# A change to a kernel

A Trainium2 kernel in raw Bass. Each change is traced through the code before it is run; then its result is given, and at the end why.

## The inputs

From the reference program:

~~~python
D_MODEL = 1024
BATCH = 1
SEQ = 512
DEPTH = 2
DEC_BATCH = 1
DEC_SEQ = 64
PAST_LEN = 256
CHUNK = 64
EPS = 1e-6
ROPE_THETA = 10000.0
D_FF = 2816
NEG = -1e30
MLP_CHUNK = 128
A_GROUPS = 4
A_GDIM = 64
A_WIDTH = A_GROUPS * A_GDIM
B_HEADS = 8
B_KV_HEADS = 2
B_HEAD_DIM = 64
B_GROUP = B_HEADS // B_KV_HEADS
B_Q = B_HEADS * B_HEAD_DIM
B_KV = B_KV_HEADS * B_HEAD_DIM
WINDOW = 128
C_HEADS = 4
C_Q_LORA = 384
C_KV_LORA = 128
C_NOPE = 64
C_ROPE = 32
C_V = 64
MLA_Q_BLOCK = 128
SPLIT_SIZES = (A_WIDTH, A_WIDTH, B_Q, B_KV, B_KV, C_Q_LORA, C_KV_LORA, C_ROPE)
D_IN = sum(SPLIT_SIZES)
D_MIX = A_WIDTH + B_Q + C_HEADS * C_V
kernel_name = "hymba_chunk_stream_encoder_step"
_drawn_inputs = setup_inputs
def setup_inputs(seed: int = 0) -> dict:
    key = jax.random.key(seed)
    ks = iter(jax.random.split(key, 32))
    def nrm(shape, scale):
        return jax.random.normal(next(ks), shape, jnp.float32) * scale
    def gain(shape):
        return 1.0 + nrm(shape, 0.02)
    swa_c = min(WINDOW, PAST_LEN)
    return {
        "x_prompt": nrm((BATCH, SEQ, D_MODEL), 1.0),
        "x_sample": nrm((DEC_BATCH, DEC_SEQ, D_MODEL), 1.0),
        "cache_swa_k": nrm((DEPTH, DEC_BATCH, swa_c, B_KV_HEADS, B_HEAD_DIM), 1.0),
        "cache_swa_v": nrm((DEPTH, DEC_BATCH, swa_c, B_KV_HEADS, B_HEAD_DIM), 1.0),
        "cache_mla_ckv": nrm((DEPTH, DEC_BATCH, PAST_LEN, C_KV_LORA), 1.0),
        "cache_mla_kpe": nrm((DEPTH, DEC_BATCH, PAST_LEN, C_ROPE), 1.0),
        "norm_ffn1": gain((DEPTH, D_MODEL)),
        "w1_gate": nrm((DEPTH, D_MODEL, D_FF), D_MODEL ** -0.5),
        "w1_up": nrm((DEPTH, D_MODEL, D_FF), D_MODEL ** -0.5),
        "w1_down": nrm((DEPTH, D_FF, D_MODEL), D_FF ** -0.5),
        "norm_mix": gain((DEPTH, D_MODEL)),
        "w_in": nrm((DEPTH, D_MODEL, D_IN), D_MODEL ** -0.5),
        "cm_w_s": nrm((DEPTH, A_GROUPS, MLP_CHUNK, MLP_CHUNK), MLP_CHUNK ** -0.5),
        "cm_b": 1.0 + nrm((DEPTH, A_GROUPS, MLP_CHUNK), 0.1),
        "swa_sink": nrm((DEPTH, B_HEADS), 0.5),
        "mla_norm_q": gain((DEPTH, C_Q_LORA)),
        "mla_w_uq": nrm((DEPTH, C_Q_LORA, C_HEADS * (C_NOPE + C_ROPE)), C_Q_LORA ** -0.5),
        "mla_w_uk": nrm((DEPTH, C_HEADS, C_KV_LORA, C_NOPE), C_KV_LORA ** -0.5),
        "mla_w_uv": nrm((DEPTH, C_HEADS, C_KV_LORA, C_V), C_KV_LORA ** -0.5),
        "mla_norm_kv": gain((DEPTH, C_KV_LORA)),
        "w_out": nrm((DEPTH, D_MIX, D_MODEL), D_MIX ** -0.5),
        "norm_ffn2": gain((DEPTH, D_MODEL)),
        "w2_gate": nrm((DEPTH, D_MODEL, D_FF), D_MODEL ** -0.5),
        "w2_up": nrm((DEPTH, D_MODEL, D_FF), D_MODEL ** -0.5),
        "w2_down": nrm((DEPTH, D_FF, D_MODEL), D_FF ** -0.5),
        "norm_final": gain((D_MODEL,)),
    }
def setup_inputs(seed=0):
    import zlib
    import numpy as np
    out = dict(_drawn_inputs(seed))
    spreads = {}
    factors = {'norm_ffn1': 4.591,
     'swa_sink': 64.0,
     'mla_norm_q': 8.0,
     'mla_norm_kv': 2.875,
     'norm_ffn2': 5.832,
     'norm_final': 7.832,
     'cache_swa_k': 4.142,
     'cache_swa_v': 3.46,
     'cache_mla_ckv': 6.667,
     'cache_mla_kpe': 8.0,
     'cm_b': 4.206}
    for name, (base, spread) in spreads.items():
        noise = np.random.default_rng([zlib.crc32(name.encode()), seed]).standard_normal(out[name].shape)
        drawn = base * np.exp(spread * noise) if base else spread * noise
        out[name] = __import__('jax').numpy.asarray(drawn.astype(out[name].dtype))
    for name, factor in factors.items():
        out[name] = (out[name] * factor).astype(out[name].dtype)
    return out
~~~

## The kernel

This version passes the check below. Parts that the changes do not touch are left out, as marked.

~~~python
from contextlib import ExitStack
import concourse.bass as bass
import numpy as np
from concourse import mybir
F32 = mybir.dt.float32
F32R = mybir.dt.float32r
ACT = mybir.ActivationFunctionType
ALU = mybir.AluOpType
AX_X = mybir.AxisListType.X
P = 128
D_MODEL, D_FF, DEPTH = 1024, 2816, 2
SEQ, DEC = 512, 64
NT = SEQ + DEC
HALF = NT // 2
QUARTER_T = NT // 4
KD = D_MODEL // P
# ... lines 17 to 22 left out
C_HEADS, C_Q, C_KV, C_NOPE, C_ROPE, C_V = 4, 384, 128, 64, 32, 64
# ... lines 24 to 55 left out
EVEN_K, ODD_K = slice(BLOCK_K, BLOCK_K + KD, 2), slice(BLOCK_K + 1, BLOCK_K + KD, 2)
# ... lines 57 to 111 left out
MIX = [t.partition("@")[0] for t in PLAN]
# ... lines 113 to 203 left out
def before_in_pair(step):
    at = MIX.index(step)
    return last_in_pair(MIX[:at], psum_pair(step))
# ... lines 207 to 211 left out
    prior = before_in_pair(step)
    scalar, vector = [], []
    if prior is not None:
        for engine, name in evacuated(prior):
# ... lines 216 to 232 left out
        "tv": lambda: ["z:v.0"],
        "tk": lambda: ["rot:k.2"],
        "rkv": lambda: ["tckv.1"],
        "tkpe": lambda: ["rot:kpe.2"],
        "tva": lambda: [f"z:va{arg}.0"],
        "a": lambda: ["tw.0"],
        "qp": lambda: ["z:cq2.1"],
        "qn": lambda: ["z:cq2.1"],
        "S": lambda: ["rot:k.2"] + [f"rot:q{2 * swa_unit(arg)[1] + e}.2" for e in range(2)],
        "MS": lambda: ["rot:qp.2", "rot:kpe.2", f"qn:{mla_unit(arg)[1]}.0"],
        "T": lambda: [vector_ops(f"E:{arg}")[-1]],
        "MT": lambda: [vector_ops(f"ME:{arg}")[-1]],
        "A": lambda: ["a:0.3", "a:1.3"],
        "B": lambda: [f"O:{n}.0" for n in range(UNITS)],
    }.get(kind, list)()
    return scalar, vector
# ... lines 249 to 254 stand in the diff
        def at(name, shape, dtype, offset):
            return nc.alloc_sbuf_tensor_at(name, shape, dtype, offset=offset)
        def sb(name, shape, dtype=F32):
            return ctx.enter_context(nc.sbuf_tensor(name, shape, dtype))
        U = NT * 4
        ACT_BYTES, X_BYTES, TEMP_BYTES = 2 * KF * U, 2 * KD * U, 2 * U
        RING_BYTES = RING * SLOT * 4
        arena_len = ACT_BYTES + X_BYTES + TEMP_BYTES + RAW * SLOT * 4 + 2 * RING_BYTES
        arena0 = (nc.sbuf_base + 31) // 32 * 32
        sb("arena", [P, arena_len // 4])
        act0, x0, temp0 = arena0, arena0 + ACT_BYTES, arena0 + ACT_BYTES + X_BYTES
        h = sb("h", [P, KD, NT])
        raw0 = temp0 + TEMP_BYTES
        high0 = raw0 + RAW * SLOT * 4
        low0 = high0 + RING_BYTES
        raw = [at(f"raw{r}", [P, SLOT], F32, raw0 + r * SLOT * 4) for r in range(RAW)]
        wh = [at(f"w_high{r}", [P, SLOT], F32R, high0 + r * SLOT * 4) for r in range(RING)]
# ... lines 272 to 276 left out
        wl = [at(f"w_low{r}", [P, SLOT], F32R, low0 + r * SLOT * 4) for r in range(RING)]
# ... lines 278 to 280 left out
        ident = sb("ident", [P, P])
# ... lines 282 to 285 left out
        gains = sb("gains", [P, N_GAINS])
# ... lines 287 to 302 left out
        xh = at("x_high", [P, KD, NT], F32R, x0)
        xl = at("x_low", [P, KD, NT], F32R, x0 + KD * U)
        fh = at("hidden_high", [P, KF, NT], F32R, act0 + KF * U)
        fl = at("hidden_low", [P, KF, NT], F32R, act0)
        hid = at("hidden", [P, KF, NT], F32, act0)
        UNIT = 7 * HALF * 4
        unit_at = [x0, x0 + 2 * UNIT, act0 + 22 * U, act0 + 22 * U + 2 * UNIT]
        tr = [at(f"t_parts{g}", [P, 2, 2, 7, HALF], F32R, unit_at[2 * g]) for g in range(2)]
        tf = [at(f"t_full{g}", [P, 2, 2, 7, HALF], F32, unit_at[2 * g]) for g in range(2)]
        acc = [at(f"outputs{b}", [P, 8, HALF], F32, (act0 + 36 * U, x0 + 4 * UNIT)[b]) for b in range(2)]
        b12 = at("b12", [P, KP, 2, HALF], F32R, act0 + 9 * U)
        x_even = at("x_even", [P, KP, HALF], F32, act0 + 2 * U)
        x_odd = at("x_odd", [P, KP, 2, HALF], F32, act0 + 4 * U)
        set_raw = [at("set_raw0", [P, KP, 2, 2 * P], F32, raw0), at("set_raw1", [P, KP, 2, 2 * P], F32, act0 + 40 * U)]
        ch = at("chunk_high", [P, 8, KP, P], F32R, high0)
        cl = at("chunk_low", [P, 8, KP, P], F32R, low0)
        cf = at("chunk_sum", [P, 8, KP, P], F32, low0)
        td = at("down_parts", [P, 4, 2, 3, HALF], F32R, x0)
        tdf = at("down_full", [P, 4, 2, 3, HALF], F32, x0)
        down_raw = at("down_raw", [P, 4, 2, 2 * P], F32, x0 + 4 * 2 * 3 * HALF * 4)
        down_acc = at("down_sums", [P, 5, HALF], F32, x0 + 4 * 2 * 3 * HALF * 4 + 4 * 2 * 2 * P * 4)
        y_in = at("y_in", [P, KD, NT], F32, x0)
        cursor = [act0]
        def mix(name, shape, dtype=F32):
            t = at(name, shape, dtype, cursor[0])
            cursor[0] += (int(np.prod(shape[1:])) * 4 + 31) // 32 * 32
# ... lines 329 to 340 left out
        cursor[0] += U
        cqh = at("cq_high", [P, KQ, NT], F32R, cq_at)
        cql = at("cq_low", [P, KQ, NT], F32R, cq_at + KQ * U)
# ... lines 344 to 347 left out
        ws = at("w_s", [P, A_GROUPS, P], F32, pT0_at)
        ck = at("cache_k", [P, P], F32, pT0_at + 3072)
        ckpe4 = at("cache_kpe4", [P, 2, 4, C_ROPE], F32, pT0_at + 4096)
# ... lines 351 to 365 left out
        q_scale = mix("q_scale", [P, 5])
        neg_q_scale = mix("neg_q_scale", [P, 5])
        assert cursor[0] <= x0, cursor[0] - x0
        work = at("work", [P, NT], F32, temp0)
        zr = [sq_tmp, at("z_swapped1", [P, NT], F32, temp0 + U)]
        squares = [at(f"square{m}", [P, NT], F32, act0 + (2 * KD + m) * U) for m in range(6)] + [sq_tmp, at("square7", [P, NT], F32, x0 + 4 * UNIT + 2 * HALF * 4)]
        cursor[0] = x0
        KEYS = PAST + NT
        knT = [mix(f"k_nopeT{j}", [P, KEYS]) for j in range(2)]
        qnT = [mix(f"q_nopeT{j}", [P, NT]) for j in range(2)]
        qpT = mix("q_peT", [P, NT])
        kpeT = mix("kpeT", [P, NT])
        kpe_rep = mix("kpe_rep", [P, NT])
        rot32 = mix("rot32", [P, P])
        cos32 = mix("cos32", [P, NT])
        sin32 = mix("sin32", [P, NT])
        vc_tok = mix("vc_tok", [P, 7, C_HEADS * C_V])
# ... lines 383 to 389 stand in the diff
            return ps[p][:, :, 0:HALF]
        def two(t):
            return t.rearrange("p (a n) -> p a n", a=2)
        def flat(p):
            return ps[p][:, :, :].rearrange("p a n -> p (a n)")
        def sem(name):
            return ctx.enter_context(nc.semaphore(name))
        waits_passed = sem("waits_passed")
        raw_loaded = [sem(f"raw_loaded{r}") for r in range(RAW)]
# ... lines 399 to 404 stand in the diff
        const_made, gains_T, gains_ready = sem("const_made"), sem("gains_transposed"), sem("gains_ready")
        xT_done = sem("xT_done")
        h_ready, xh_ready, x_ready = sem("h_ready"), sem("xh_ready"), sem("x_ready")
        sq_folded = sem("sq_folded")
        sq_made, sq_added = sem("sq_made"), sem("sq_added")
        sum_done, root_done, rms_ready = sem("sum_done"), sem("root_done"), sem("rms_ready")
        g_scaled, silu_done, prod_ready = sem("g_scaled"), sem("silu_done"), sem("prod_ready")
        set_in = [sem(f"set_in{b}") for b in range(2)]
        chunk_high, chunk_sum, chunk_used = sem("chunk_high"), sem("chunk_sum"), sem("chunk_used")
        low_by_dve, low_by_pool = sem("low_by_dve"), sem("low_by_pool")
        left_made, out_made = sem("left_made"), sem("out_made")
        b12_high, b12_ready = sem("b12_high"), sem("b12_ready")
        t_even, t_odd, t_sum = sem("t_even"), sem("t_odd"), sem("t_sum")
        t_high = [sem(f"t_high{n}") for n in range(4)]
        t_ready = [sem(f"t_ready{n}") for n in range(7)]
        fh_ready, f_ready = sem("hidden_high_ready"), sem("hidden_ready")
        c_part_done = sem("c_part_done")
# ... lines 422 to 438 left out
        def slot_done(eng, layer, s, ahead=0):
            eng.wait_ge(slot_used, layer * SLOTS + ahead + (RING + s + 1))
        def pe_did(eng, layer, name):
            if name in SLOT_ENDS:
                slot_done(eng, layer, SLOT_ENDS[name])
            else:
                eng.wait_ge(pe_step, layer * len(PE_STEPS) + (PE_STEPS.index(name) + 1))
        def act_did(eng, layer, name):
            eng.wait_ge(act_step, layer * len(ACT_STEPS) + (ACT_STEPS.index(name) + 1))
        def dve_did(eng, layer, name):
            eng.wait_ge(dve_step, layer * len(DVE_STEPS) + (DVE_STEPS.index(name) + 1))
        def updates(layer, phase):
            return KD + layer * (3 * KD) + KD * phase
        MIX_IN_FIRST = 16 * 17
        N_MIX_IN = MIX_IN_FIRST + 16 * 3
        N_STORES = 9
        block = ctx.enter_context(nc.Block())
# ... lines 456 to 467 stand in the diff
                for r in (0, C_ROPE):
                    sp.dma_start(rep32[r:r + C_ROPE, :], a["const"][4, 0:C_ROPE]).then_inc(consts_in, 16)
            def into(s, layer, ahead, pairs):
                sp.wait_ge(low_ready, layer * SLOTS + ahead + (s + 1))
                stand_alone(sp)
                assert len(pairs) == slot_dmas(s)
                for dst, src in pairs:
                    sp.dma_start(dst, src).then_inc(raw_loaded[s % RAW], 16)
            def tiles(s, n, k0=0):
                return raw[s % RAW][:, k0 * P:(k0 + n) * P].rearrange("p (k c) -> p k c", c=P)
            def gate_up(layer, w, w_up, w_gate):
                def load(i, b):
                    cols = slice(i * 2 * P, (i + 1) * 2 * P) if isinstance(i, int) else bass.ds(i * (2 * P), 2 * P)
                    src = (w_up, w_gate)[b][layer].rearrange("(k p) n -> p k n", p=P)[:, :, cols]
                    stand_alone(sp)
                    sp.dma_start(set_raw[b][:, :, :, :].rearrange("p q e c -> p (q e) c"), src).then_inc(set_in[b], 16)
                sp.wait_ge(low_ready, layer * SLOTS + ((F1D, F2D)[w] + RAW))
# ... lines 485 to 499 left out
                else:
                    sp.wait_ge(h_ready, updates(layer, 1) + 1)
# ... lines 502 to 659 left out
        def _(pool):
# ... lines 661 to 663 left out
            def low(layer, s, ahead):
                pool.wait_ge(high_ready, layer * SLOTS + ahead + (s + 1))
                if s == KEY_SLOT:
# ... lines 667 to 669 left out
                    uq = slice(2 * KD * C_ROPE, 2 * KD * C_ROPE + KQ * P)
# ... lines 671 to 679 left out
            def plain_lows(layer, w, b):
                q = set_number(layer, w, 0, b)
                for n in range(2):
# ... lines 683 to 692 left out
                    js = slice(4 * b + 2 * n, 4 * b + 2 * n + 2)
# ... lines 694 to 708 left out
        def _(act):
            def high(layer, s, ahead=0):
# ... lines 711 to 713 left out
                if s == KEY_SLOT:
                    nc.scalar.activation(key_columns(wh[s % RING])[0], raw_keys(s), ACT.Copy).then_inc(key_high, 1)
                    nc.scalar.activation(wh[s % RING][:, 2 * KD * C_ROPE:2 * KD * C_ROPE + KQ * P], raw[s % RAW][:, KD * C_ROPE:KD * C_ROPE + KQ * P],
                                         ACT.Copy).then_inc(high_ready, 1)
                    return
                nc.scalar.activation(wh[s % RING][:, 0:n], raw[s % RAW][:, raw_from(s):raw_from(s) + n], ACT.Copy).then_inc(high_ready, 1)
            def gain_at(col):
                return gains[:, col:col + 1] if isinstance(col, int) else gains[:, bass.ds(col, 1)]
            def square(m, count):
                act.wait_ge(h_ready, count + (m + 1))
                nc.scalar.activation(squares[m][:, :], h[:, m, :], ACT.Square).then_inc(sq_made, 1)
            def square_in_turn(m, count, added):
                act.wait_ge(h_ready, count + (m + 1))
# ... lines 727 to 729 left out
            def absorb(m, count, gain_col):
                act.wait_ge(h_ready, count + (m + 1))
                nc.scalar.activation(xh[:, m, :], h[:, m, :], ACT.Copy, scale=gain_at(gain_col + m)).then_inc(xh_ready, 1)
            def even(ph, p, count, gain_col):
                act.wait_ge(h_ready, count + (2 * p + 1))
                nc.scalar.activation(tf[p // 2][:, seat(p), 1, B11, :], h[:, 2 * p, 0:HALF], ACT.Copy, scale=gain_at(gain_col + 2 * p)).then_inc(t_even, 1)
                act.wait_ge(t_even, ph * KP + (p + 1))
                nc.scalar.activation(tr[p // 2][:, seat(p), 0, B11, :], tf[p // 2][:, seat(p), 1, B11, :], ACT.Copy).then_inc(t_high[0], 1)
            def even_combined(ph, p):
                act.wait_ge(t_sum, ph * (4 * KP) + (4 * p + 1))
                nc.scalar.activation(tr[p // 2][:, seat(p), 0, T1, :], tf[p // 2][:, seat(p), 1, T1, :], ACT.Copy).then_inc(t_high[2], 1)
            def odd(ph, p, count, gain_col):
                act.wait_ge(h_ready, count + (2 * p + 2))
                nc.scalar.activation(tf[p // 2][:, seat(p), 1, B21:T1, :], two(h[:, 2 * p + 1, :]), ACT.Copy, scale=gain_at(gain_col + 2 * p + 1)).then_inc(t_odd, 1)
                act.wait_ge(t_odd, ph * KP + (p + 1))
                nc.scalar.activation(tr[p // 2][:, seat(p), 0, B21:T1, :], tf[p // 2][:, seat(p), 1, B21:T1, :], ACT.Copy).then_inc(t_high[1], 1)
            def combined(ph, p):
                act.wait_ge(t_sum, ph * (4 * KP) + (4 * p + 4))
                nc.scalar.activation(tr[p // 2][:, seat(p), 0, T2:, :], tf[p // 2][:, seat(p), 1, T2:, :], ACT.Copy).then_inc(t_high[3], 1)
            def chunk(q, b, j):
# ... lines 750 to 755 left out
                nc.scalar.activation(ch[:, j], src, ACT.Copy).then_inc(chunk_high, 1)
# ... lines 757 to 759 left out
            def keep_scale(ph, part, pair, half):
                act.wait_ge(scale_made, 2 * ph + part + 1)
                nc.scalar.activation(rms[:, part * HALF:(part + 1) * HALF], ps[pair][:, half, 0:HALF], ACT.Copy).then_inc(rms_spread, 1)
            def gate_up(layer, w, base_slot, slot_free):
# ... lines 764 to 769 left out
                def during(i, b):
# ... lines 771 to 779 left out
                    nc.scalar.activation(acc[b][:, P1, :], ps[ALONE][:, b, 0:HALF], ACT.Copy).then_inc(left_made, 1)
# ... lines 781 to 813 left out
                plain_tiles(layer, w, layer * KD + (G_FFN1, G_FFN2)[w], updates(layer, (-1, 1)[w]), slot_free)
# ... lines 815 to 821 left out
            def split_hidden(ph, k):
                act.wait_ge(prod_ready, ph * KF + (k + 1))
                stand_alone(act)
                nc.scalar.activation(fh[:, k, :], hid[:, k, :], ACT.Copy).then_inc(fh_ready, 1)
            def block_high(ph, t):
# ... lines 827 to 837 left out
                nc.scalar.activation(dst, src, ACT.Copy).then_inc(dt_high, 1)
            def down_chunk(ph, g, j):
# ... lines 840 to 846 left out
                nc.scalar.activation(ch[:, down_unit(g, j)], src, ACT.Copy).then_inc(d_high, 1)
            def down(layer, w, base_slot, tail):
# ... lines 849 to 864 left out
                for g in range(4):
# ... lines 866 to 869 left out
                    if g in (1, 2):
                        act.wait_ge(h_ready, updates(layer, 2 * w) + 2 * g)
# ... lines 872 to 874 left out
                    nc.scalar.activation(down_acc[:, 4, :], ps[ALONE][:, 0, 0:HALF], ACT.Copy).then_inc(d_left, 1)
# ... lines 876 to 904 left out
            def down_to_mixing(layer):
                def tail():
                    for m in range(KD):
                        absorb(m, updates(layer, 0), layer * KD + G_MIX)
# ... lines 909 to 926 left out
            def plain_chunks(q, b, n):
# ... lines 928 to 932 left out
                nc.scalar.activation(ch[:, 4 * b + 2 * n:4 * b + 2 * n + 2], src, ACT.Copy).then_inc(chunk_high, (3, 4)[n])
            def opening(ph, q, count, gain_col, ahead, free, chunk_after=1):
                for p in range(KP):
                    act.wait_ge(h_ready, count + (2 * p + 1))
                    for half, (dst, signal) in enumerate(((tr[p // 2][:, seat(p), 0, B11, :], t_high[0]), (b12[:, p, 0, :], b12_high))):
                        nc.scalar.activation(dst, h[:, 2 * p, half * HALF:(half + 1) * HALF], ACT.Copy, scale=gain_at(gain_col + 2 * p)).then_inc(signal, 1)
                    ahead(2 * p)
                    act.wait_ge(h_ready, count + (2 * p + 2))
                    nc.scalar.activation(tr[p // 2][:, seat(p), 0, B21:T1, :], two(h[:, 2 * p + 1, :]), ACT.Copy, scale=gain_at(gain_col + 2 * p + 1)).then_inc(t_high[1], 1)
# ... lines 942 to 948 left out
            def plain_tiles(layer, w, gain_col, count, free):
                ph, q = 2 * layer + w, set_number(layer, w, 0, 0)
                def full(p):
                    nc.scalar.activation(x_even[:, p, :], h[:, 2 * p, 0:HALF], ACT.Copy, scale=gain_at(gain_col + 2 * p)).then_inc(t_even, 1)
                    nc.scalar.activation(x_odd[:, p], two(h[:, 2 * p + 1, :]), ACT.Copy, scale=gain_at(gain_col + 2 * p + 1)).then_inc(t_odd, 1)
                def keep_up(n):
                    act.wait_ge(chunk_used, 7 * q + (3, 7)[n])
                    nc.scalar.activation(acc[0][:, 2 * n:2 * n + 2, :], halves(n), ACT.Copy).then_inc(left_made, 1)
                def combined_of(p):
                    even_combined(ph, p)
                    combined(ph, p)
                full(0)
                full(1)
                free(2)
                plain_chunks(q + 1, 1, 0)
                keep_up(0)
                combined_of(0)
# ... lines 966 to 971 stand in the diff
                keep_up(1)
                combined_of(2)
                keep_scale(ph, 0, FIRST, 0)
                keep_scale(ph, 1, FIRST, 1)
                combined_of(3)
                chunk(q + 2, 0, A11)
                chunk(q + 2, 0, A12)
                for j in (S1, S2):
                    chunk(q + 2, 0, j)
                for j in (S3, S4):
                    chunk(q + 2, 0, j)
                act.wait_ge(chunk_used, 7 * q + 14)
                chunk(q + 2, 0, A22)
            def mixing(layer):
                def did(name):
                    pe_did(act, layer, name)
                def emit(ins, name):
# ... lines 989 to 992 left out
                def copy(out, src, name, **kw):
                    emit(nc.scalar.activation(out, src, ACT.Copy, **kw), name)
# ... lines 995 to 998 left out
                for step in MIX:
# ... lines 1000 to 1014 left out
                    if kind == "z":
                        dve_did(act, layer, f"{step}.0")
                        if arg == "ckv":
                            emit(nc.scalar.activation(sq_sum[:, :], ckvT[:, :], ACT.Square), "z:ckv.0")
                            copy(ckvT[:, :], ckvT[:, :], "z:ckv.1", scale=gains[:, bass.ds(layer + G_KV, 1)])
                        else:
# ... lines 1021 to 1024 left out
                            copy(cqh[:, c, :], src[:, :], f"{step}.1", scale=gains[:, bass.ds(layer * KQ + (G_Q + c), 1)])
# ... lines 1026 to 1060 left out
                    elif kind == "sumq":
                        dve_did(act, layer, "sumx.1")
                        for n, (src, width) in enumerate(((squares_tok, C_KV), (ps[p][:, 0, 0:5], C_Q))):
                            emit(nc.scalar.activation(roots[:, 5 * n:5 * n + 4], src[:, 0:4], ACT.Sqrt, bias=eps[:, 0:1],
                                                      scale=D_MODEL / width), f"{step}.{2 * n}")
                            emit(nc.scalar.activation(roots[0:DEC, 5 * n + 4:5 * n + 5], src[0:DEC, 4:5], ACT.Sqrt, bias=eps[0:DEC, 0:1],
                                                      scale=D_MODEL / width), f"{step}.{2 * n + 1}")
# ... lines 1068 to 1102 left out
                        copy(mh[:, 2 + 2 * jj:4 + 2 * jj, t0:t0 + nq], ps[p][:, 0, 0:2 * nq].rearrange("p (j n) -> p j n", j=2), f"{step}.0")
                    elif kind == "vc":
                        if arg == 0:
                            copy(vc_tok[:, 0:4, :], flat(p).rearrange("p (t c) -> p t c", t=4), "vc:0.0")
                        else:
                            copy(vc_tok[:, 4:6, :], ps[p][:, 0, :].rearrange("p (t c) -> p t c", t=2), "vc:1.0")
                            copy(vc_tok[0:DEC, 6, :], ps[p][0:DEC, 1, 0:C_HEADS * C_V], "vc:1.1")
                    elif kind == "MO":
                        i, pair, t0, nq, keys = mla_unit(arg)
                        copy(mh[:, 6 + pair, t0:t0 + nq], ps[p][:, 0, 0:nq], f"{step}.0")
                assert emitted[0] == len(ACT_STEPS)
            for f in range(4):
                c = slice(f * (D_MODEL // 4), (f + 1) * (D_MODEL // 4))
                act.dma_start(x_tok[:, 0:4, c], a["x_prompt"][0].rearrange("(t p) d -> p t d", p=P)[:, :, c]).then_inc(x_in[f], 16)
            def x_copy(m):
                act.wait_ge(xT_done, m + 1)
                nc.scalar.activation(h[:, m, :], flat(X_PAIR[m])[:, 0:NT], ACT.Copy).then_inc(h_by_act, 1)
# ... lines 1120 to 1128 stand in the diff
            for layer in range(DEPTH):
                gate_up(layer, 0, F1D, (lambda r: slot_done(act, layer - 1, F2D + 12 + r)) if layer else (lambda r: None))
                down_to_mixing(layer)
                mixing(layer)
                act.wait_ge(mix_stored, (layer + 1) * (16 * N_STORES))
                opening(2 * layer + 1, set_number(layer, 1, 0, 0), updates(layer, 1), layer * KD + G_FFN2,
                        lambda m: None, lambda r: slot_done(act, layer, CC - 2 + r))
                gate_up(layer, 1, F2D, lambda r: slot_done(act, layer, CC - 2 + r))
                down_to_gate_up(layer)
            last = updates(DEPTH, 0)
            def last_square(half):
                part = slice(half * HALF, (half + 1) * HALF)
                act.wait_ge(last_h, half + 1)
                if half == 0:
                    act.wait_ge(sq_added, 2 * KD * DEPTH)
                nc.scalar.activation(sq_tmp[:, part], h[:, KD - 1, part], ACT.Square).then_inc(sq_made, 1)
            def y_half(t):
                t0, n = TILES[t]
                act.wait_ge(y_done, t + 1)
                nc.scalar.activation(y_tok[0:n, t, 0:512], ps[t % 4][0:n, 0, :], ACT.Copy, scale=root_tok[0:n, t:t + 1]).then_inc(y_left, 1)
# ... lines 1149 to 1163 left out
        def _(pe):
# ... lines 1165 to 1177 left out
            def tile_w(s, k, off=0):
                c = slice(off + k * P, off + (k + 1) * P)
# ... lines 1180 to 1186 left out
            def gate_up(layer, w, x_count):
                ph = 2 * layer + w
                def one_set(i, b):
# ... lines 1190 to 1193 left out
                    for j in range(7):
# ... lines 1195 to 1199 left out
                        if opens and (b == 0 and j in (A11, A12, S1, S4)):
                            pe.wait_ge(h_ready, x_count + {A11: 5, A12: 6, S1: 7, S4: 8}[j])
# ... lines 1202 to 1232 left out
                def spread_quarters(part, pair, half):
                    pe.wait_ge(rms_ready, 3 * layer + 2 * w + 1)
                    for n in range(2):
                        g, col = 2 * part + n, n * QUARTER_T
                        mm = nc.tensor.matmul(ps[pair][:, half, col:col + QUARTER_T], ident[:, 32 * g:32 * g + 1].broadcast_to([P, P]),
# ... lines 1238 to 1251 left out
                def first_tiles():
                    for n, p in ((0, 0), (None, 6), (None, 7), (0, 1), (1, 0), (1, 1), (0, 2), (1, 2), (0, 3), (1, 3)):
                        if n is None:
                            x_transposes(p)
# ... lines 1256 to 1266 left out
                            mm.then_inc(chunk_used, (3, 4)[n])
                def plain_tile(b, n):
                    q = set_number(layer, w, 0, b)
                    pe.wait_ge(h_ready, x_count + (5 + 2 * b + n))
                    if b == 0 and n == 0:
                        pe.wait_ge(plain_low, 3 * plain_before(layer, w) + 1)
                    elif b == 1:
                        pe.wait_ge(plain_low, 3 * plain_before(layer, w) + n + 2)
                    else:
                        pe.wait_ge(low_by_pool, 2 * q + (n + 1))
                    arrival = b == 0 and n == 0
                    order = [(e, p) for p in range(KP) for e in range(2)] if arrival else [(e, p) for e in range(2) for p in range(KP)]
                    for at_k, (e, p) in enumerate(order):
                            if arrival:
                                for signal, count in ((t_ready[B21], ph * KP),) if e else ((t_ready[B11], ph * KP), (b12_ready, plain_before(layer, w) * KP)):
                                    pe.wait_ge(signal, count + (p + 1))
                            mm = tile_part(b, n, at_k, e, p)
# ... lines 1284 to 1289 stand in the diff
                    plain_tile(0, 1)
                pe.wait_ge(sq_folded, KP * (ph + 1))
                pe.wait_ge(h_ready, x_count + KD)
                sum_quarters(3, 0, squares[::2])
                plain_tile(1, 0)
                pe.wait_ge(root_done, 2 * ph + 2)
                pe.wait_ge(left_made, set_number(layer, w, 0, 0) + 2)
                for part in range(2):
                    spread_quarters(part, FIRST, part)
                plain_tile(1, 1)
                one_set(1, 0)
                one_set(1, 1)
                with pe.Fori(2, MP) as i:
                    for b in range(2):
                        one_set(i, b)
            def release(mm):
                mm.then_inc(slot_used, 1)
            def down(layer, w, base_slot, phase, between=None):
# ... lines 1308 to 1337 left out
                def block_set(g):
                    n = down_set(ph, g)
                    for j in range(7):
# ... lines 1341 to 1350 left out
                        elif j == S1:
                            if g < 3:
                                pe.wait_ge(h_part, H_PARTS * ph + g + 3)
                            else:
                                pe.wait_ge(h_ready, updates(layer, phase) + 6)
# ... lines 1356 to 1386 left out
            def mixing(layer):
                s = ZIN
                for step in MIX:
# ... lines 1390 to 1425 left out
                    elif kind == "rkv":
                        for t, (t0, n) in enumerate(TILES):
                            dst = ps[p][:, 0, t * P:(t + 1) * P] if t < 4 else ps[p][:, 1, 0:n]
                            mm = nc.tensor.transpose(dst, ckv_tok[0:n, t, :], ident[0:n, 0:n])
                    elif kind == "tw":
                        if step == min(("tw", "tc"), key=MIX.index):
                            pe.wait_ge(mix_in, layer * N_MIX_IN + MIX_IN_FIRST)
                        for g in range(A_GROUPS):
                            mm = nc.tensor.transpose(ps[p][:, 1, g * P:(g + 1) * P], ws[:, g, :], ident[:, :])
                    elif kind == "tc":
                        if step == min(("tw", "tc"), key=MIX.index):
                            pe.wait_ge(mix_in, layer * N_MIX_IN + MIX_IN_FIRST)
                        nc.tensor.transpose(ps[p][:, 0, 0:P], ck[:, :], ident[:, :])
                        for b in range(2):
                            nc.tensor.transpose(ps[p][:, 0, (1 + b) * P:(2 + b) * P], cckv[:, b, :], ident[:, :])
                        for b in range(2):
                            mm = nc.tensor.transpose(ps[p][:, 1, b * P:(b + 1) * P], ckpe4[:, b, :, :].rearrange("p c r -> p (c r)"), ident[:, :])
# ... lines 1443 to 1451 left out
                    elif kind in ("tv", "tckv", "tkpe", "tva"):
                        rows = C_ROPE if kind == "tkpe" else P
                        src = {"tv": vT, "tckv": ckvT, "tkpe": kpeT, "tva": zs[1 - arg] if kind == "tva" else None}[kind]
                        stand_alone(pe)
                        for t, (t0, n) in enumerate(TILES):
                            dst = ps[p][0:n, 0, t * rows:(t + 1) * rows] if t < 4 else ps[p][0:n, 1, 0:rows]
                            mm = nc.tensor.transpose(dst, src[0:rows, t0:t0 + n], ident[0:rows, 0:rows])
                    elif kind == "tk":
                        nc.tensor.transpose(ps[p][:, 0, 0:P], kT[:, 3 * P:4 * P], ident[:, :])
                        mm = nc.tensor.transpose(ps[p][0:DEC, 1, 0:P], kT[:, SEQ:NT], ident[:, :])
                    elif kind == "a":
                        for t, (_, n) in enumerate(TILES):
                            for g in (2 * arg, 2 * arg + 1):
                                r = 64 * (g % 2)
                                c = slice(g * A_GDIM, (g + 1) * A_GDIM)
# ... lines 1467 to 1477 left out
                    elif kind == "S":
# ... lines 1479 to 1481 left out
                        for e in range(2):
                            for held, at0, n, col in runs:
                                for g in range(2):
                                    r = slice(64 * g, 64 * g + 64)
                                    mm = nc.tensor.matmul(ps[p][0:nq, g, e * 256 + col:e * 256 + col + n], qT[2 * jj + e][r, t0:t0 + nq], held[r, at0:at0 + n], start=True, stop=True)
                    elif kind == "MS":
                        i, pair, t0, nq, keys = mla_unit(arg)
                        W = sum(n for _, n in keys)
                        for j in range(2):
                            r = slice(64 * j, 64 * j + 64)
                            nc.tensor.matmul(ps[p][0:nq, j, 0:W], qnT[pair][r, t0:t0 + nq], knT[pair][r, SEQ:KEYS] if i == 4 else knT[pair][r, 0:W],
                                             start=True, stop=False)
                        for k_pe, at0, col, n in ((ckpeT, 0, 0, PAST), (kpeT, SEQ, PAST, DEC)) if i == 4 else ((kpeT, 0, 0, W),):
                            for j in range(2):
                                r = slice(32 * (2 * pair + j), 32 * (2 * pair + j) + 32)
                                mm = nc.tensor.matmul(ps[p][0:nq, j, col:col + n], qpT[r, t0:t0 + nq], k_pe[r, at0:at0 + n],
                                                      start=False, stop=col + n == W)
                    elif kind in ("T", "MT"):
# ... lines 1500 to 1503 left out
                        for k, (tile, n) in enumerate(keys):
                            for j in range(heads):
                                mm = nc.tensor.transpose(flat(p)[0:n, k * w + j * nq:k * w + (j + 1) * nq],
                                                         probs[0:nq, j * wide + k * P:j * wide + k * P + n], ident[0:nq, 0:nq])
                    elif kind == "O":
                        i, jj, t0, nq, keys = swa_unit(arg)
                        for k, (tile, n) in enumerate(keys):
                            for g in range(2):
                                r = slice(64 * g, 64 * g + 64)
# ... lines 1513 to 1515 left out
                    elif kind == "vc":
                        stand_alone(pe)
                        for n, t in enumerate(((0, 1, 2, 3), (4, 5, 6))[arg]):
                            keys = ckvT[:, t * P:(t + 1) * P] if t < 4 else cT[:, (t - 3) * P:(t - 2) * P] if t < 6 else ckvT[:, SEQ:NT]
                            rows = DEC if t == 6 else P
                            mm = nc.tensor.matmul(flat(p)[0:rows, n * 256:(n + 1) * 256], keys, wuv[:, :, :].rearrange("p h v -> p (h v)"), start=True, stop=True)
                    elif kind == "MO":
                        i, pair, t0, nq, keys = mla_unit(arg)
                        for k, (tile, n) in enumerate(keys):
                            row = tile if i < 4 else (4, 5, 6)[k]
                            for j in range(2):
                                c = slice((2 * pair + j) * C_V, (2 * pair + j + 1) * C_V)
                                mm = nc.tensor.matmul(ps[p][64 * j:64 * j + 64, 0, 0:nq], vc_tok[0:n, row, c],
# ... lines 1529 to 1535 left out
            def c_part(layer):
                for m in range(KD):
# ... lines 1538 to 1544 left out
                        dve_did(pe, layer, max((f"MO:{n}.0" for n in range(UNITS)), key=DVE_STEPS.index))
                    if m >= 4:
                        pe.wait_ge(h_ready, updates(layer, 1) + (m - 3))
                    tiles = [(*tile_w(s, 4 * k + c), mh[:, 6 + k, :], ml[:, 6 + k, :]) for k in range(2)]
                    mm = product(m % 4, tiles)
                    mm.then_inc(slot_used if c == 3 else c_part_done, 1)
            def x_transposes(m):
                if m == 3:
                    pe.wait_ge(gains_ready, 1)
                if m >= 4:
                    pe.wait_ge(h_ready, m - 1)
                for t, (t0, n) in enumerate(TILES):
                    if t == 0 and m % 2 == 0:
                        pe.wait_ge(x_in[m // 2], 16)
                    if t == 4 and m == 0:
                        pe.wait_ge(x_sample_in, 16)
                    dst = ps[X_PAIR[m]][:, 0, t * P:(t + 1) * P] if t < 4 else ps[X_PAIR[m]][:, 1, 0:n]
# ... lines 1562 to 1574 stand in the diff
                t0, n = TILES[t]
                dst = ps[t % 4][0:n, m // 4, (m % 4) * P:(m % 4 + 1) * P]
                return nc.tensor.transpose(dst, y_in[:, m, t0:t0 + n], ident[:, :])
            def square_sum(t, src, first, end):
                t0, n = TILES[t]
                pair, bank = SUMS_AT[t]
                return nc.tensor.matmul(ps[pair][0:n, bank, HALF + t:HALF + t + 1], src[:, t0:t0 + n], mean_d[:, 0:1], start=first, stop=end)
            def early_tokens():
                pe.wait_ge(h_ready, last - 1)
                pe.wait_ge(y_ready, KD - 1)
                pe.wait_ge(last_h, 1)
                pe.wait_ge(sq_added, 2 * KD * DEPTH)
                pe.wait_ge(sq_made, last)
                for t in range(2):
                    square_sum(t, sq_sum, True, False)
                    mm = square_sum(t, sq_tmp, False, True)
                mm.then_inc(sum_done, 1)
# ... lines 1592 to 1628 left out
        def _(dve):
            def absorb_low(m, count, x_count, gain_col):
                gain = gains[:, gain_col:gain_col + 1] if isinstance(gain_col, int) else gains[:, bass.ds(gain_col, 1)]
                dve.wait_ge(h_ready, count + 1)
# ... lines 1633 to 1639 left out
            def add_out(m, p, scale):
                nc.vector.scalar_tensor_tensor(out=two_h(m), in0=halves(p), scalar=scale, in1=two_h(m),
                                               op0=ALU.mult, op1=ALU.add).then_inc(h_ready, 1)
            def add_down(ph, m, count):
# ... lines 1644 to 1646 left out
                if m >= 3:
                    dve.wait_ge(h_ready, count + (2, 4, 5, 6, 7)[m - 3])
# ... lines 1649 to 1651 left out
                if m >= 5:
                    dve.wait_ge(h_part, H_PARTS * ph + (m + 1))
                    dve.wait_ge(h_ready, count + m)
                ins = nc.vector.tensor_tensor(two_h(m), scratch, two_h(m), ALU.add)
                ins.then_inc(h_part if m < 5 else h_ready, 1)
            def block_first(ph, g, count):
# ... lines 1658 to 1660 left out
                dve.wait_ge(h_ready, count + 2 * g)
# ... lines 1662 to 1676 left out
            def block_third(ph, g):
# ... lines 1678 to 1686 left out
                for e in range(2):
# ... lines 1688 to 1692 left out
                    ins.then_inc(h_ready if m < 5 else h_part, 1)
# ... lines 1694 to 1775 left out
            def gain_of(col):
                return gains[:, col:col + 1]
            def even_sum(ph, p, count, gain_col, x=None):
                dve.wait_ge(h_ready, count + (2 * p + 1))
# ... lines 1780 to 1792 left out
            def t_low(ph, p, t):
                part = slice(t, t + (2 if t == B21 else 1))
# ... lines 1795 to 1802 left out
            def gate_up(layer, w, base_slot):
# ... lines 1804 to 1892 left out
                def plain_tiles():
                    q, gain_col, count = set_number(layer, w, 0, 0), layer * KD + (G_FFN1, G_FFN2)[w], updates(layer, (-1, 1)[w])
# ... lines 1895 to 2008 left out
            def down_to_mixing(layer):
# ... lines 2010 to 2014 left out
                def tail(plain_out, square_of):
                    for m in range(KD):
                        if m >= 6:
                            plain_out(m)
                        absorb_low(m, count + m, layer * KD + m, layer * KD + G_MIX + m)
# ... lines 2020 to 2022 left out
            def down_to_gate_up(layer):
                count, ph, gain_col = updates(layer, 2), 2 * layer + 2, layer * KD + (G_FFN1 + KD)
                q = set_number(layer + 1, 0, 0, 0)
                def tail(plain_out, square_of):
                    if layer + 1 == DEPTH:
                        for m in range(KD - 1):
                            if m >= 6:
                                plain_out(m)
                            dve.wait_ge(h_ready, count + m + 1)
# ... lines 2032 to 2041 left out
            def plain_chunk_low(q, b, n):
                dve.wait_ge(chunk_high, 7 * q + (3, 7)[n])
                js = slice(4 * b + 2 * n, 4 * b + 2 * n + 2)
# ... lines 2045 to 2069 left out
            def mixing(layer):
# ... lines 2071 to 2085 left out
                for step in MIX:
# ... lines 2087 to 2095 left out
                    if kind == "z":
# ... lines 2097 to 2109 left out
                        rows = 2 * C_ROPE if arg == "kpe" else P
                        emit(nc.vector.tensor_tensor(rows2(dst)[0:rows], halves(p)[0:rows], rows2(rms)[0:rows], ALU.mult), names[0])
                        if arg.startswith("cq"):
# ... lines 2113 to 2115 left out
                            emit(nc.vector.scalar_tensor_tensor(out=cql[:, c, :], in0=dst[:, :], scalar=gains[:, bass.ds(layer * KQ + (G_Q + c), 1)],
# ... lines 2117 to 2227 left out
                    elif kind == "O":
                        i, jj, t0, nq, keys = swa_unit(arg)
                        js = slice(2 + 2 * jj, 4 + 2 * jj)
# ... lines 2231 to 2246 left out
            def arrive(m):
                if m % 2 == 0:
                    dve.wait_ge(h_by_act, m // 2 + 1)
                    if m:
                        dve.wait_ge(h_ready, m)
                    dve.sem_inc(h_ready, 1)
                else:
                    dve.wait_ge(xT_done, m + 1)
                    nc.vector.tensor_copy(h[:, m, :], flat(X_PAIR[m])[:, 0:NT]).then_inc(h_ready, 1)
            opening(0, 0, 0, 0, arrive)
            for layer in range(DEPTH):
# ... lines 2258 to 2269 left out
                opening(2 * layer + 1, set_number(layer, 1, 0, 0), plain_before(layer, 1), layer * KD + G_FFN2, mixed)
# ... lines 2271 to 2273 left out
            def last_update(half):
                part, m = slice(half * HALF, (half + 1) * HALF), KD - 1
# ... lines 2276 to 2278 left out
                else:
                    dve.wait_ge(h_part, H_PARTS * ph + KD)
                    dve.wait_ge(h_ready, last - 1)
# ... lines 2282 to 2297 left out
            y_scales(slice(0, 2), 1)
# ... lines 2299 to 2302 left out
            y_scales(slice(2, 5), 2)
            for t in range(2, 5):
                y_half(t)
_INS = ["x_prompt", "x_sample", "cache_swa_k", "cache_swa_v", "cache_mla_ckv", "cache_mla_kpe",
        "norm_ffn1", "w1_gate", "w1_up", "w1_down", "norm_mix", "w_in", "cm_w_s", "cm_b", "swa_sink",
        "mla_norm_q", "mla_w_uq", "mla_w_uk", "mla_w_uv", "mla_norm_kv", "w_out",
        "norm_ffn2", "w2_gate", "w2_up", "w2_down", "norm_final"]
_OUTS = [(1, SEQ, D_MODEL), (1, DEC, D_MODEL),
# ... lines 2311 to 2314 left out
def matrices():
# ... lines 2316 to 2321 left out
    out[3] = 1.0 / D_MODEL
# ... lines 2323 to 2334 left out
def kernel(**inputs):
# ... lines 2336 to 2343 left out
    for name, value in given.items():
        v = _np.ascontiguousarray(value)
        arrays[f"in_{name}_dram"] = v
        args[name] = nc.dram_tensor(f"in_{name}_dram", v.shape, _mybir.dt.from_np(v.dtype), kind="ExternalInput").ap()
    outs = [nc.dram_tensor(f"out_{i}_dram", shape, _mybir.dt.float32, kind="ExternalOutput").ap()
            for i, shape in enumerate(_OUTS)]
# ... lines 2350 to 2352 left out
~~~

## The check

Each version is built for the chip and then run in the instruction-level simulator with its race detector on. The run must end, and the outputs must be finite and agree with the reference within bounds. A version can fail by a data race, a semaphore race, a deadlock, NaN or inf, wrong values, a read of memory that it has not written, or a refusal by the build. The simulator fills memory that was never written with NaN and refuses most reads of bytes that still belong to an earlier tile. The race detector takes semaphore waits and drains, with what follows from them, as order. Queue order serves between TensorE's matmuls and transposes, except in the row-tile case below; on another engine it does not order a compute instruction's write after an earlier compute instruction's read, whatever the distance. It also counts as data races, when nothing orders them, two engines on one PSUM bank and 32-partition quadrant, reads included; two matmuls from different row tiles of one tiling mode into one bank and quadrant; and two Pool instructions in which different Q7 cores both read or both write the same 16 partitions, the cores being counted from each operand's start partition. A wait on an engine's compute instruction covers its earlier compute instructions. Most reads of SBUF or PSUM bytes last written under another tensor's name are refused, padding included.

## Change 1, to the kernel above

~~~diff
--- before.py
+++ after.py
@@ -249,6 +249,7 @@
 AHEAD = [1, 2]
 G_FFN1, G_MIX, G_FFN2, G_Q, G_KV = 0, 24, 40, 56, 62
 N_GAINS = 64
+EARLY_ROWS, LATE_ROW = 2 * KD, 64
 def build(nc, a, outs):
     ctx = ExitStack()
     with ctx:
@@ -383,7 +384,7 @@
         kpe_tok = mix("kpe_tok", [P, 5, C_ROPE])
         assert cursor[0] <= temp0
         x_tok = at("x_tok", [P, 5, D_MODEL], F32, act0)
-        g_rows = at("gain_rows", [N_GAINS, P], F32, act0 + 5 * D_MODEL * 4)
+        g_rows = at("gain_rows", [LATE_ROW + N_GAINS - EARLY_ROWS, P], F32, act0 + 14 * U)
         y_tok = at("y_tok", [P, 5, D_MODEL], F32, act0)
         ps = [ctx.enter_context(nc.psum_tensor(f"pair{p}", [P, 2, 512], F32)) for p in range(4)]
         def halves(p):
@@ -399,6 +400,7 @@
         high_ready, low_ready, slot_used = sem("high_ready"), sem("low_ready"), sem("slot_used")
         key_high, key_low = sem("key_high"), sem("key_low")
         ident_in, consts_in, gain_rows_in = sem("ident_in"), sem("consts_in"), sem("gain_rows_in")
+        late_rows_in = sem("late_gain_rows_in")
         x_in = [sem(f"x_in{f}") for f in range(4)]
         x_sample_in = sem("x_sample_in")
         first_in = sem("first_half_in")
@@ -456,12 +458,15 @@
         @block.sync
         def _(sp):
             sp.dma_start(ident[:, :], a["const"][0]).then_inc(ident_in, 16)
-            for row, name in ((0, "norm_ffn1"), (G_MIX, "norm_mix"), (G_FFN2, "norm_ffn2"),
-                              (G_Q, "mla_norm_q"), (G_KV, "mla_norm_kv")):
-                src = a[name].rearrange("l (m p) -> (l m) p", p=P)
-                sp.dma_start(g_rows[row:row + src.shape[0], :], src).then_inc(gain_rows_in, 16)
-            sp.dma_start(g_rows[2 * KD:3 * KD, :], a["norm_final"].rearrange("(m p) -> m p", p=P)).then_inc(gain_rows_in, 16)
+            def rows(name):
+                return a[name].rearrange("l (m p) -> (l m) p", p=P)
+            sp.dma_start(g_rows[0:EARLY_ROWS, :], rows("norm_ffn1")).then_inc(gain_rows_in, 16)
             sp.dma_start(x_tok[0:DEC, 4, :], a["x_sample"][0]).then_inc(x_sample_in, 16)
+            late = LATE_ROW - EARLY_ROWS
+            for row, name in ((G_MIX, "norm_mix"), (G_FFN2, "norm_ffn2"), (G_Q, "mla_norm_q"), (G_KV, "mla_norm_kv")):
+                src = rows(name)
+                sp.dma_start(g_rows[late + row:late + row + src.shape[0], :], src).then_inc(late_rows_in, 16)
+            sp.dma_start(g_rows[late + 2 * KD:late + 3 * KD, :], a["norm_final"].rearrange("(m p) -> m p", p=P)).then_inc(late_rows_in, 16)
             def constants():
                 sp.dma_start(mean_d[:, :], a["const"][3]).then_inc(consts_in, 16)
                 sp.dma_start(rot64[:, :], a["const"][1]).then_inc(consts_in, 16)
@@ -966,6 +971,9 @@
                 free(3)
                 plain_chunks(q + 1, 1, 1)
                 combined_of(1)
+                if ph == 0:
+                    act.wait_ge(gains_T, 2)
+                    nc.scalar.activation(gains[:, EARLY_ROWS:], ps[3][:, 1, EARLY_ROWS:N_GAINS], ACT.Copy).then_inc(gains_ready, 1)
                 root(ph, ps[3][:, 0, 0:QUARTER_T])
                 full(2)
                 full(3)
@@ -1120,9 +1128,9 @@
             def ahead_of_first(m):
                 if m % 2 == 0 and m + 2 < KD:
                     x_copy(m + 2)
+            act.wait_ge(gains_T, 1)
+            nc.scalar.activation(gains[:, 0:EARLY_ROWS], ps[3][:, 1, 0:EARLY_ROWS], ACT.Copy).then_inc(gains_ready, 1)
             x_copy(0)
-            act.wait_ge(gains_T, 1)
-            nc.scalar.activation(gains[:, :], ps[3][:, 1, 0:N_GAINS], ACT.Copy).then_inc(gains_ready, 1)
             act.wait_ge(gains_ready, 1)
             act.wait_ge(const_made, 3)
             opening(0, 0, 0, 0, ahead_of_first, lambda r: None, 0)
@@ -1284,6 +1292,10 @@
                     mm.then_inc(chunk_used, (3, 4)[n])
                 if ph == 0:
                     first_tiles()
+                    pe.wait_ge(h_ready, KD)
+                    pe.wait_ge(late_rows_in, 5 * 16)
+                    late = slice(LATE_ROW, LATE_ROW + N_GAINS - EARLY_ROWS)
+                    nc.tensor.transpose(ps[3][:, 1, EARLY_ROWS:N_GAINS], g_rows[late, :], ident[late, late]).then_inc(gains_T, 1)
                     pe.wait_ge(consts_in, 4 * 16)
                 else:
                     plain_tile(0, 0)
@@ -1562,13 +1574,12 @@
                     mm = nc.tensor.transpose(dst, x_tok[0:n, t, m * P:(m + 1) * P], ident[0:n, 0:n])
                 mm.then_inc(xT_done, 1)
             pe.wait_ge(const_made, 2)
-            for n in range(4):
+            for n in range(3):
                 nc.tensor.matmul(ps[0][:, 0, 0:HALF], sq_sum[:, 0:P], sq_sum[:, 0:HALF], start=True, stop=True)
             pe.wait_ge(ident_in, 16)
-            x_transposes(0)
-            pe.wait_ge(gain_rows_in, 6 * 16)
-            nc.tensor.transpose(ps[3][:, 1, 0:N_GAINS], g_rows[:, :], ident[0:N_GAINS, 0:N_GAINS]).then_inc(gains_T, 1)
-            for m in range(1, 6):
+            pe.wait_ge(gain_rows_in, 16)
+            nc.tensor.transpose(ps[3][:, 1, 0:EARLY_ROWS], g_rows[0:EARLY_ROWS, :], ident[0:EARLY_ROWS, 0:EARLY_ROWS]).then_inc(gains_T, 1)
+            for m in range(6):
                 x_transposes(m)
             last = updates(DEPTH, 0)
             def y_chunk(t, m):
~~~

### Trace

1. The hunks, in order.
- `EARLY_ROWS, LATE_ROW = 2 * KD, 64`: 16 and 64.
- `g_rows` becomes [112, 128] at `act0 + 14 * U`, previously [64, 128] at act0 + 20480.
- New semaphore `late_rows_in`.
- SP: `norm_ffn1` alone increments `gain_rows_in`. After the `x_sample` load, five DMAs increment `late_rows_in`.
- ACT `plain_tiles`: at ph 0, waits `gains_T` 2 and copies `ps[3][:, 1, 16:64]` to `gains[:, 16:]`.
- ACT start: the early gains copy (16 columns) moves ahead of `x_copy(0)`.
- PE `gate_up`: at ph 0, after `first_tiles()`, waits on `h_ready` and `late_rows_in`, then a transpose into `ps[3]` bank 1, columns 16:64.
- PE start: three warm matmuls instead of four, the early transpose before `x_transposes(0)`, and the loop over m runs 0..5.

2. Row numbers. `late = LATE_ROW - EARLY_ROWS` = 48. `norm_final` goes to rows 64..71; `G_MIX` 24 to 72..87; `G_FFN2` 40 to 88..103; `G_Q` 56 to 104..109 (2·384/128 = 6 rows); `G_KV` 62 to 110..111. Rows 64..111 are filled with no gap, and 64 + 64 − 16 = 112 is the tensor's height. `norm_ffn1` fills rows 0..15. Rows 16..63 are never written. The reads are `g_rows[0:EARLY_ROWS, :]` and `g_rows[late, :]` with `slice(64, 112)`, so neither touches them. Late column 16 + j takes row 64 + j: `norm_final` lands at gains 16..23, mix at 24, ffn2 at 40, q at 56, kv at 62, the old layout.

3. DMA counts. `gain_rows_in` has one DMA and `pe.wait_ge(gain_rows_in, 16)`; `late_rows_in` has four plus one, and `5 * 16` = 80. Both waits are for the full total, which the Trainium skill's DMA page requires because an intermediate value does not say which bytes landed. No printed line waits on `gain_rows_in` for the old 96.

4. Does the new place of `g_rows` collide? U = 2304. It spans 14U..14U+512 bytes. `x_tok` covers 0..20480 bytes (below 9U); `x_even` 2U..4U; `x_odd` 4U..8U; `b12` 9U..13U (4·2·288·4 = 9216 = 4U); `squares` start at 16U; `t_parts1` at 22U; `acc[0]` at 36U; `set_raw1` at 40U. So 13U..16U is clear during the opening. The old place, 20480..20992, would have met `b12` at 20736, and the late rows are now read after `b12` is written.
The remaining owner is `hid[:, 14, :]`. The plain tiles cover output blocks 0 and 1 and the PE loop continues with `pe.Fori(2, MP)`, so block 14 is produced from PE results issued after the late transpose. The DVE's wait for those covers that transpose, and with it the DMAs that PE had waited for. Mixing tensors over act0 come later still.

5. The early path. PE: `ident_in`, `gain_rows_in`, transpose into `ps[3][:, 1, 0:16]`, `gains_T` = 1, then `x_transposes(0)`. ACT waits `gains_T` 1, copies, `gains_ready` = 1, then `x_copy(0)` waits `xT_done` 1. Apart from the `x_in` loads, which ACT issues before its wait on `gains_T`, PE needs nothing from ACT until m = 3, whose `pe.wait_ge(gains_ready, 1)` is satisfied before `x_copy(0)`. No cycle.
Is columns 0:16 enough for those released by `gains_ready` 1? The opening uses gain column 0 onward for layer 0, and layer 1's `G_FFN1 + KD` uses 8..15. Both lie inside the early part.

6. The late transpose's operands. `g_rows[64:112, :]` starts at partition 64 with 48 rows, and `ident[late, late]` starts there too, a 48×48 identity block. Start 64 is one of the permitted starts on the Trainium skill's TensorE page, and 64 + 48 = 112 stays inside the 64-row tile. The output is [128, 48] fp32 in 192 bytes of one bank, from partition 0. Legal.

7. Row tiles in `ps[3]` bank 1. The late transpose runs on row tile 64. `x_transposes` writes `ps[X_PAIR[m]][:, 1, 0:n]` with n = 64 from `x_tok[0:64]`, row tile 0 of the same mode. `X_PAIR`'s list is left out; the m == 3 wait suggests pair 3 takes part, perhaps with m = 7. Queue order would not serve across row tiles. The line `pe.wait_ge(h_ready, KD)` supplies order: `h_ready` reaches 8 only after `dve.wait_ge(xT_done, m + 1)` for m = 7 and its copy, and even m come through `h_by_act`. So all x transposes and their readers have finished. The wait closes both the tile hazard and a bank clash with the DVE's read.

8. Can `h_ready` 8 be held up? `x_transposes(6)` and `(7)` are issued inside `first_tiles`, already past, and the passing code itself waits `h_ready, x_count + KD` before `sum_quarters`. ACT reaches the new wait after `combined_of(1)`. The printed waits before it are `chunk_used` 3 from `first_tiles`, `t_sum` from DVE, and `free`, which is empty in layer 0. The work following on ACT, `root`, needs sums issued after the late transpose. PE's new waits need only SP's unconditional DMAs and the arrivals. No loop of waits appears.

9. Who touches `ps[3]` bank 1 next? `sum_quarters(3, 0, ...)` writes pair 3 and `root` reads `ps[3][:, 0, ...]`, bank 0, so ACT reading bank 1 does not collide there. `plain_tile(1, 0)`'s pair is in left-out lines, but it runs while `root` may still read pair 3, and a tile uses both banks, so it cannot be pair 3. A later tile may be: `plain_tile(1, 1)` follows `pe.wait_ge(root_done, 2 * ph + 2)`. On ACT the gains copy precedes `root`, and a wait on a compute instruction covers its engine's earlier compute instructions. Should that tile write pair 3, its write is ordered after the read. A bank-wide clear of written-bits by the late transpose hurts no open group, since `keep_up` shows `first_tiles` accumulates in pairs 0 and 1.

10. Readers of `gains[:, 16:]`. The first are `absorb` and `absorb_low` with `G_MIX`. On ACT, same-queue order is not enough, but `keep_scale` does `act.wait_ge(scale_made, ...)`; the scale spread on PE comes after `root_done`, so ACT's own copy is behind that wait. DVE's down work waits on PE's later results, which follow the same `root_done`. Bytes 0:16 read at the time of the copy are disjoint from 16:64. The WAR side is empty: nobody reads 16:64 earlier in printed lines.

11. `gains_T` is incremented only by PE, twice, and `gains_ready` only by ACT, twice; each wait names an ordered count. Dropping one warm matmul removes no producer. One more semaphore is small growth; the total cannot be formed.

12. Weighing: no fault was met. The riskiest new access is the late transpose from row tile 64 into `ps[3]` bank 1, closed by `pe.wait_ge(h_ready, KD)` before it and `root_done` after it. Residual doubt lies in unseen lines using pair 3 or `gains`. The forecast is a pass.

Verdict before the run: it passes the check (chance of passing: 86 in 100).

### Result

The version passed the check. It also gave the right result on a Trainium2 chip.

## Why change 1 passed

A near version failed with a data race:

~~~text
RaceCondition: Single-core race (core 0)
WRITE(b12_70) without proper synchronization with prior op WRITE(gain_rows_144) that updates late_gain_rows_in to 16, but this WRITE only waited on late_gain_rows_in >= 0. The prior op is SDMA packets on HWDGE queue of SP (qSPDynamicHW) engines 0,1,2,3,4,5,6,7,8,9,10,11,12,13,14,15 (#3 on engine 0).
Prior Instruction I-152 :  SP DMACopy out=[dt.float32@gain_rows_144_set+9216:[[128, 16], [1, 128]]] in=[dt.float32@in_norm_mix_dram_set:[[128, 16], [1, 128]]] queue=qSPDynamicHW mode=Copy oob_is_err=True cce_op=AluOpType.bypass single_packet=False ant_dge_precooked=True  update:S[late_gain_rows_in]+=16
[cut]
~~~

From that version to this one:

~~~diff
--- before.py
+++ after.py
@@ -385,5 +385,5 @@
         assert cursor[0] <= temp0
         x_tok = at("x_tok", [P, 5, D_MODEL], F32, act0)
-        g_rows = at("gain_rows", [LATE_ROW + N_GAINS - EARLY_ROWS, P], F32, act0 + 5 * D_MODEL * 4)
+        g_rows = at("gain_rows", [LATE_ROW + N_GAINS - EARLY_ROWS, P], F32, act0 + 14 * U)
         y_tok = at("y_tok", [P, 5, D_MODEL], F32, act0)
         ps = [ctx.enter_context(nc.psum_tensor(f"pair{p}", [P, 2, 512], F32)) for p in range(4)]
~~~

The change splits the gain load. Five late DMAs now signal `late_rows_in`, and PE waits for their 80 only after `first_tiles()`. ACT's opening waits only for the early part, `gains_ready` 1, and then writes `b12[:, p, 0, :]`. So the late rows may still be landing while `b12` is written. They need bytes of their own.

With U = 2304, `b12` starts at 9U = 20736 bytes from `act0` and ends at 13U = 29952. At `act0 + 5 * D_MODEL * 4` the rows took 20480 to 20992, the last 256 bytes inside `b12`. The near run names that pair: a late DMA at element offset 9216, row 72, which is `norm_mix`, against a write of `b12`, with `late_gain_rows_in` waited on only to 0. Which engine made that write is not printed; the printed writer is ACT's in `opening`.

The line `act0 + 14 * U` moves the rows to 32256 to 32768, clear of `b12` and below `squares` at 16U. Among the printed tensors, block 14 of `hid` and of `fl`, and perhaps mixing tensors, reuse those bytes, likely only after PE has waited `late_rows_in` for `5 * 16`. The rule, from the check and the message, is that a write over a DMA's bytes must be ordered behind that DMA, as by a wait on its full count. The skill's DMA page agrees that the full increment shows the data has landed.

The trace in hindsight. The forecast was right. Step 4 decided it: it places the old address against `b12` at 20736 and finds 13U to 16U free, which is the near version's fault and its cure. Recounted, no step's conclusion is false, but some details are, among them: step 4 calls `hid` block 14 the remaining owner although `fl` is also placed at `act0`, and the "Bytes 0:16" of step 10 are columns of `gains`. Steps 7, 9 and 10 leaned on left-out lines: the list `X_PAIR`, the pair of `plain_tile(1, 0)` and the producer of `scale_made`. The pass settles in the simulator that no race arises there, and the chip run gave the right result, but which pairs those tiles use remains unprinted. Step 4's order for `hid` block 14 also passes through DVE lines that are left out.

To carry over. When part of a load is made to land later under its own semaphore, recompute in bytes which tensors share its destination, and check that each of their writes before the new wait lies elsewhere.
